# A change to a kernel

A Trainium2 kernel in Tile. Each change is traced through the code before it is run; then its result is given, and at the end why.

## The inputs

From the reference program:

~~~python
D_MODEL = 1024
BATCH = 1
SEQ = 512
DEPTH = 2
N_EVEN = (DEPTH + 1) // 2
N_ODD = DEPTH // 2
ATTN_HEADS = 4
QK_DIM = 64
V_DIM = 2 * QK_DIM
ATTN_WIDTH = ATTN_HEADS * V_DIM
Q_BLOCK = 128
LRU_WIDTH = D_MODEL // 2
LRU_HEADS = 4
LRU_HEAD_DIM = LRU_WIDTH // LRU_HEADS
CONV_WIDTH = 4
LRU_C = 8.0
LRU_MIN_RAD = 0.9
LRU_MAX_RAD = 0.999
Q_COLS = ATTN_HEADS * 2 * QK_DIM
K_COLS = ATTN_HEADS * 2 * QK_DIM
V_COLS = ATTN_WIDTH
IN_COLS = Q_COLS + K_COLS + V_COLS + 2 * LRU_WIDTH
MIX_WIDTH = ATTN_WIDTH + LRU_WIDTH
FOURIER_GROUPS = 4
FOURIER_GROUP_DIM = D_MODEL // FOURIER_GROUPS
D_FF = -(-8 * D_MODEL // (3 * 256)) * 256
EPS = 1e-6
kernel_name = 'hybrid_diffattn_rglru_fnet_encoder'
_drawn_inputs = setup_inputs
def setup_inputs(seed: int = 0) -> dict:
    key = jax.random.key(seed)
    ks = jax.random.split(key, 24)
    f32 = jnp.float32
    D = D_MODEL
    nrm = lambda k, shape, s: jax.random.normal(k, shape, f32) * s
    gain = lambda k, shape: 1.0 + 0.05 * jax.random.normal(k, shape, f32)
    rad2 = jax.random.uniform(ks[20], (N_EVEN, 2, LRU_WIDTH), f32,
                              LRU_MIN_RAD ** 2, LRU_MAX_RAD ** 2)
    a0 = jnp.sqrt(rad2)
    return {
        'x': jax.random.normal(ks[0], (BATCH, SEQ, D), f32),
        'ln_mix_pre': gain(ks[1], (DEPTH, D)),
        'ln_mix_post': gain(ks[2], (DEPTH, D)),
        'ln_ffn_pre': gain(ks[3], (DEPTH, D)),
        'ln_ffn_post': gain(ks[4], (DEPTH, D)),
        'w_in': nrm(ks[5], (N_EVEN, D, IN_COLS), D ** -0.5),
        'w_mix_out': nrm(ks[6], (N_EVEN, MIX_WIDTH, D), MIX_WIDTH ** -0.5),
        'lambda_q1': nrm(ks[7], (N_EVEN, QK_DIM), 0.1),
        'lambda_k1': nrm(ks[8], (N_EVEN, QK_DIM), 0.1),
        'lambda_q2': nrm(ks[9], (N_EVEN, QK_DIM), 0.1),
        'lambda_k2': nrm(ks[10], (N_EVEN, QK_DIM), 0.1),
        'attn_subln': gain(ks[11], (N_EVEN, V_DIM)),
        'conv_w': nrm(ks[12], (N_EVEN, CONV_WIDTH, LRU_WIDTH), CONV_WIDTH ** -0.5),
        'conv_b': nrm(ks[13], (N_EVEN, LRU_WIDTH), 0.01),
        'lru_w_a': nrm(ks[14], (N_EVEN, 2, LRU_HEADS, LRU_HEAD_DIM, LRU_HEAD_DIM), LRU_HEAD_DIM ** -0.5),
        'lru_b_a': nrm(ks[15], (N_EVEN, 2, LRU_WIDTH), 0.01),
        'lru_w_i': nrm(ks[16], (N_EVEN, 2, LRU_HEADS, LRU_HEAD_DIM, LRU_HEAD_DIM), LRU_HEAD_DIM ** -0.5),
        'lru_b_i': nrm(ks[17], (N_EVEN, 2, LRU_WIDTH), 0.01),
        'lru_lambda': jnp.log(a0) - jnp.log1p(-a0),
        'w_fourier_out': nrm(ks[18], (N_ODD, D, D), D ** -0.5),
        'w_ffn_gate': nrm(ks[19], (DEPTH, D, D_FF), D ** -0.5),
        'w_ffn_up': nrm(ks[21], (DEPTH, D, D_FF), D ** -0.5),
        'w_ffn_down': nrm(ks[22], (DEPTH, D_FF, D), D_FF ** -0.5),
    }
def setup_inputs(seed=0):
    import zlib
    import numpy as np
    out = dict(_drawn_inputs(seed))
    spreads = {}
    factors = {'lambda_q2': 5.371,
     'lambda_k2': 26.618,
     'lru_b_a': 51.938,
     'lru_b_i': 31.575,
     'lambda_q1': 64.0,
     'lambda_k1': 64.0}
    for name, (base, spread) in spreads.items():
        noise = np.random.default_rng([zlib.crc32(name.encode()), seed]).standard_normal(out[name].shape)
        drawn = base * np.exp(spread * noise) if base else spread * noise
        out[name] = __import__('jax').numpy.asarray(drawn.astype(out[name].dtype))
    for name, factor in factors.items():
        out[name] = (out[name] * factor).astype(out[name].dtype)
    return out
~~~

## The kernel

This version passes the check below.

~~~python
import math
from contextlib import ExitStack
import numpy as np
import concourse.bass as bass
import concourse.tile as tile
from concourse import mybir
from concourse._compat import with_exitstack
from concourse.masks import make_identity
F32 = mybir.dt.float32
F32R = mybir.dt.float32r
AF = mybir.ActivationFunctionType
ALU = mybir.AluOpType
AX = mybir.AxisListType
P = 128
D = 1024
S = 512
NT = S // P
KD = D // P
DFF = 2816
NF = DFF // P
HEADS = 4
QK = 64
EPS = 1e-6
LAM_INIT = 0.2
LRU_C = 8.0
NTILE = 33
NRAW = 3
@with_exitstack
def encoder_kernel(
    ctx: ExitStack,
    tc: tile.TileContext,
    x, ln_mix_pre, ln_mix_post, ln_ffn_pre, ln_ffn_post, w_in, w_mix_out,
    lambda_q1, lambda_k1, lambda_q2, lambda_k2, attn_subln, conv_w, conv_b,
    lru_w_a, lru_b_a, lru_w_i, lru_b_i, lru_lambda, w_fourier_out,
    w_ffn_gate, w_ffn_up, w_ffn_down, alibi, dft_pos, dft_ch,
    out,
):
    nc = tc.nc
    V, A, G, T = nc.vector, nc.scalar, nc.gpsimd, nc.tensor
    const = ctx.enter_context(tc.tile_pool(name="const", bufs=1))
    xpool = ctx.enter_context(tc.tile_pool(name="xpool", bufs=1))
    hpool = ctx.enter_context(tc.tile_pool(name="hpool", bufs=1))
    gpool = ctx.enter_context(tc.tile_pool(name="gpool", bufs=2))
    raws = ctx.enter_context(tc.tile_pool(name="raws", bufs=NRAW))
    tiles = ctx.enter_context(tc.tile_pool(name="tiles", bufs=NTILE))
    small = ctx.enter_context(tc.tile_pool(name="small", bufs=8))
    psum = ctx.enter_context(tc.tile_pool(name="psum", bufs=8, space=bass.MemoryType.PSUM))
    uid = [0]
    def nm(s):
        uid[0] += 1
        return f"{s}_{uid[0]}"
    def tile1k(name, dtype=F32):
        return tiles.tile([P, 1024], dtype, name=nm(name), tag="t")
    def pair(name, dtype=F32):
        t_ = tile1k(name, dtype)
        return t_[:, 0:S], t_[:, S:2 * S]
    def bank(name):
        return psum.tile([P, S], F32, name=nm(name), tag="ps")
    def sm(name, n=1):
        return small.tile([P, n], F32, name=nm(name), tag=f"sm{n}")
    def f(ap):
        return ap.bitcast(F32)
    def order_after(ins, others):
        for b in others:
            tc.add_manual_dep(
                ins.ins, b.ins.name,
                mybir.DependencyInfo(mybir.DependencyClass.NoSync, mybir.DependencyReason.DATA),
                reason="order",
            )
    sets = {"name": None, "prev": [], "cur": []}
    def act(out_, in_, func, name, **kw):
        ins = A.activation(out_, in_, func, **kw)
        if sets["name"] != name:
            sets.update(name=name, prev=sets["cur"], cur=[])
        order_after(ins, sets["prev"])
        sets["cur"].append(ins)
        return ins
    def split(hi, lo, src, lo_eng=V):
        A.copy(hi, src)
        lo_eng.tensor_tensor(out=lo, in0=src, in1=f(hi), op=ALU.subtract)
    def mm3(ps, l, r, start, stop):
        T.matmul(ps, lhsT=l[0], rhs=r[0], start=start, stop=False)
        T.matmul(ps, lhsT=l[0], rhs=r[1], start=False, stop=False)
        T.matmul(ps, lhsT=l[1], rhs=r[0], start=False, stop=stop)
    def gbc(ap, l, name, eng=G, after=None):
        g = gpool.tile([P, D], F32, name=nm(name), tag="g")
        d = eng.dma_start(g, ap[l:l + 1, :].broadcast_to([P, D]))
        if after is not None:
            order_after(d, [after])
        return g
    xt = [xpool.tile([P, D], F32, name=f"x{t}", tag=f"x{t}") for t in range(NT)]
    def load_x(t, n=1):
        for i in range(n):
            sl = slice(i * D // n, (i + 1) * D // n)
            nc.sync.dma_start(xt[t][:, sl], x[t * P:(t + 1) * P, sl])
    load_x(0, 2)
    g_pre0 = gbc(ln_mix_pre, 0, "gpre", nc.sync)
    units = []
    def unit_cols(ap, c0):
        return ("c", ap[:, c0:c0 + 256].rearrange("(kt p) f -> p kt f", p=P))
    def unit_rows(ap, r0):
        return ("r", ap[r0:r0 + 256, :].rearrange("(kt p) f -> p kt f", p=P))
    for u in (4, 5, 6, 7, "lru", 0, 2, 1, 3, 8, 9):
        if u == "lru":
            units.append(("l", None))
        else:
            units.append(unit_cols(w_in, u * 256))
    for u in (0, 2, 3, 1):
        units.append(unit_rows(w_mix_out, u * 256))
    def ffn_units(l):
        for u in range(NF // 2):
            units.append(unit_cols(w_ffn_gate[l], u * 256))
            units.append(unit_cols(w_ffn_up[l], u * 256))
        for u in range(NF // 2):
            units.append(unit_rows(w_ffn_down[l], u * 256))
    ffn_units(0)
    for u in range(4):
        units.append(unit_rows(w_fourier_out, u * 256))
    ffn_units(1)
    prepped = {}
    emitted = [0]
    consumed = [0]
    def prep_half():
        i = emitted[0]
        if i >= len(units):
            return
        kind, ap = units[i]
        halves = prepped.setdefault(i, [])
        h = len(halves)
        raw = raws.tile([P, 1024], F32, name=nm("raw"), tag="raw")
        if kind == "c":
            nc.sync.dma_start(raw.rearrange("p (k c) -> p k c", c=256), ap[:, 4 * h:4 * h + 4, :])
        elif kind == "r":
            nc.sync.dma_start(raw, ap[:, h, :])
        else:
            nc.sync.dma_start(raw.rearrange("p (dh j) -> p dh j", j=P),
                              (lru_w_a, lru_w_i)[h].rearrange("d h i j -> i (d h) j"))
        hi, lo = tile1k("whi", F32R), tile1k("wlo", F32R)
        split(hi, lo, raw)
        halves.append((hi, lo))
        if h:
            emitted[0] += 1
    def prep_one():
        prep_half()
        prep_half()
    def next_unit(ahead=3):
        i = consumed[0]
        consumed[0] += 1
        while emitted[0] <= i + ahead and emitted[0] < len(units):
            prep_one()
        return prepped.pop(i)
    def wcol(unit, kt, c0, n):
        hi, lo = unit[kt // 4]
        o = (kt % 4) * 256 + c0
        return hi[:, o:o + n], lo[:, o:o + n]
    ident = const.tile([P, P], F32, name="ident")
    make_identity(nc, ident)
    mhalf = const.tile([P, 4], F32, name="mhalf")
    V.memset(mhalf, -0.5)
    def inv_sqrt(m):
        r = sm("r")
        G.tensor_tensor(out=r, in0=m, in1=mhalf[:, 0:1], op=ALU.pow)
        return r
    def inv_rms(ssa, ssb, n):
        m0, m = sm("m"), sm("m")
        V.tensor_scalar(out=m0, in0=ssa, scalar1=n * EPS, scalar2=None, op0=ALU.add)
        V.tensor_scalar(out=m, in0=ssb, scalar1=m0, scalar2=1.0 / n, op0=ALU.add, op1=ALU.mult)
        return inv_sqrt(m)
    def pre_stats(t, junk):
        ss = [sm("ss"), sm("ss")]
        for h in range(2):
            A.activation(junk[h], xt[t][:, h * S:(h + 1) * S], AF.Square, accum_out=ss[h])
        return inv_rms(ss[0], ss[1], D)
    hn = {}
    def new_hn():
        hn["hi"] = hpool.tile([P, KD, S], F32R, name=nm("hnhi"), tag="hnhi")
        hn["lo"] = hpool.tile([P, KD, S], F32R, name=nm("hnlo"), tag="hnlo")
    def hns(kt, c0=0, n=S):
        return hn["hi"][:, kt, c0:c0 + n], hn["lo"][:, kt, c0:c0 + n]
    xn = {}
    def pre_norm(t, g):
        xs_ = pair("xn")
        r = pre_stats(t, xs_)
        for h in range(2):
            sl = slice(h * S, (h + 1) * S)
            V.scalar_tensor_tensor(out=xs_[h], in0=xt[t][:, sl], scalar=r, in1=g[:, sl], op0=ALU.mult, op1=ALU.mult)
        xn[t] = xs_
    def turn_x(t):
        for h, xh in enumerate(xn.pop(t)):
            pt = bank("pT")
            for k in range(4):
                T.transpose(pt[:, k * P:(k + 1) * P], xh[:, k * P:(k + 1) * P], ident)
            dst = slice(t * P, (t + 1) * P)
            pv = pt.rearrange("p (k c) -> p k c", c=P)
            split(hn["hi"][:, h * 4:h * 4 + 4, dst], hn["lo"][:, h * 4:h * 4 + 4, dst], pv)
    def post_norm(t, ps, g):
        ys = pair("y")
        ss = [sm("ss"), sm("ss")]
        for h in range(2):
            A.activation(ys[h], ps[h], AF.Square, accum_out=ss[h])
        r = inv_rms(ss[0], ss[1], D)
        for h in range(2):
            sl = slice(h * S, (h + 1) * S)
            y = ys[h]
            V.scalar_tensor_tensor(out=y, in0=ps[h], scalar=r, in1=g[:, sl], op0=ALU.mult, op1=ALU.mult)
            (G, V)[h].tensor_tensor(out=xt[t][:, sl], in0=xt[t][:, sl], in1=y, op=ALU.add)
    def proj_tok(ks, lhs, chunk, tail, finish, late=None, hook=None):
        ps = [[bank("pj"), bank("pj")] for _ in range(NT)]
        nk = len(ks)
        ws = {}
        ls = {}
        def w_of(i):
            if i not in ws:
                ws[i], ws[i + 1] = next_unit(3 if i + 2 < nk else 2)
            return ws[i]
        for i0 in range(0, nk - tail, chunk):
            for t in range(NT):
                for i in range(i0, i0 + chunk):
                    w = w_of(i)
                    if i not in ls:
                        ls[i] = lhs(ks[i])
                    for h in range(2):
                        mm3(ps[t][h], [a[:, t * P:(t + 1) * P] for a in ls[i]],
                            [b[:, h * S:(h + 1) * S] for b in w], i == 0, False)
                    if hook:
                        hook(i, t)
        for i in range(nk - tail, nk):
            w_of(i)
            ls[i] = lhs(ks[i])
        for t in range(NT):
            for h in range(2):
                for i in range(nk - tail, nk):
                    mm3(ps[t][h], [a[:, t * P:(t + 1) * P] for a in ls[i]],
                        [b[:, h * S:(h + 1) * S] for b in ws[i]], i == 0, i == nk - 1)
                if late and t >= 2 and h == 0:
                    late(t - 2)
            finish(t, ps[t])
        if late:
            deferred.extend((lambda: late(2), lambda: late(3)))
    deferred = []
    def col_tiles(unit_list, consume, halves):
        if halves:
            pss = [bank("pc") for _ in unit_list]
            for h in range(2):
                for (u, c), ps in zip(unit_list, pss):
                    for kt in range(KD):
                        mm3(ps[:, h * 256:(h + 1) * 256], wcol(u, kt, c, P), hns(kt, h * 256, 256), kt == 0, kt == KD - 1)
                    if deferred and (h == 1 or c == P):
                        deferred.pop(0)()
            for i, ps in enumerate(pss):
                consume(i, ps)
        else:
            for i, (u, c) in enumerate(unit_list):
                ps = bank("pc")
                for kt in range(KD):
                    mm3(ps, wcol(u, kt, c, P), hns(kt), kt == 0, kt == KD - 1)
                consume(i, ps)
    vs = []
    def make_v(t, between=None):
        ps = bank("pv")
        for j in range(2):
            if j and between:
                between()
            for kt in range(KD):
                mm3(ps[:, j * 256:(j + 1) * 256], hns(kt, t * P, P), wcol(uv[j], kt, 0, 256), kt == 0, kt == KD - 1)
        hl = pair("v", F32R)
        split(*hl, ps)
        vs.append(hl)
    new_hn()
    pre_norm(0, g_pre0)
    prep_half()
    turn_x(0)
    prep_half()
    load_x(1)
    pre_norm(1, g_pre0)
    prep_half()
    load_x(2)
    prep_half()
    load_x(3)
    uv = [next_unit(0), next_unit(0)]
    for t in range(2, NT):
        pre_norm(t, g_pre0)
    make_v(0, lambda: turn_x(1))
    turn_x(2)
    prep_one()
    make_v(1, lambda: turn_x(3))
    vecs = {}
    row0 = 0
    vrows = const.tile([P, P], F32, name="vrows")
    V.memset(vrows, 0.0)
    for name, ap in (
        ("cw", conv_w[0].rearrange("k (c p) -> (k c) p", p=P)),
        ("cb", conv_b[0].rearrange("(c p) -> c p", p=P)),
        ("ba", lru_b_a[0].rearrange("d (c p) -> (d c) p", p=P)),
        ("bi", lru_b_i[0].rearrange("d (c p) -> (d c) p", p=P)),
        ("lamv", lru_lambda[0].rearrange("d (c p) -> (d c) p", p=P)),
        ("subg", attn_subln[0].rearrange("(c p) -> c p", p=P)),
        ("g1", ln_mix_pre[1].rearrange("(c p) -> c p", p=P)),
    ):
        n = ap.shape[0]
        nc.sync.dma_start(vrows[row0:row0 + n, :], ap)
        vecs[name] = (row0, n)
        row0 += n
    lv = const.tile([P, 4, QK], F32, name="lv")
    for n, ap in enumerate((lambda_q1, lambda_k1, lambda_q2, lambda_k2)):
        nc.sync.dma_start(lv[:, n, :], ap[0:1, :].broadcast_to([P, QK]))
    uxr = [next_unit(1), next_unit(0)]
    xc, xcs = [None] * 4, [None] * 4
    vcols = const.tile([P, P], F32, name="vcols")
    cw, cb, ba, bi, lamv, subg, g1 = (vcols[:, r:r + n] for r, n in vecs.values())
    def turn_vecs():
        pvec = bank("pvec")
        T.transpose(pvec[:, 0:P], vrows, ident)
        V.tensor_copy(vcols, pvec[:, 0:P])
    xcp = [None] * 2
    def take_xr(c, ps):
        if c % 2 == 0:
            xcp[c // 2] = pair("xc")
        y = xcp[c // 2][c % 2]
        A.activation(y, ps, AF.Identity, bias=cb[:, c:c + 1], scale=cw[:, 8 + c:9 + c])
        for k, (o, i_) in ((0, (slice(2, S), slice(0, S - 2))), (1, (slice(1, S), slice(0, S - 1))), (3, (slice(0, S - 1), slice(1, S)))):
            V.scalar_tensor_tensor(out=y[:, o], in0=ps[:, i_], scalar=cw[:, k * 4 + c:k * 4 + c + 1], in1=y[:, o], op0=ALU.mult, op1=ALU.add)
        xc[c], xcs[c] = y, pair("xcs", F32R)
        split(*xcs[c], y)
    def make_xr(c):
        ps = bank("pxr")
        for kt in range(KD):
            mm3(ps, wcol(uxr[c // 2], kt, (c % 2) * P, P), hns(kt), kt == 0, kt == KD - 1)
        take_xr(c, ps)
    turn_vecs()
    make_xr(0)
    prep_one()
    make_xr(1)
    prep_one()
    lam2 = const.tile([P, 2], F32, name="lam2")
    lj = const.tile([P, QK], F32, name="lj")
    for m in range(2):
        V.tensor_tensor(out=lj, in0=lv[:, 2 * m, :], in1=lv[:, 2 * m + 1, :], op=ALU.mult)
        V.reduce_sum(out=lam2[:, m:m + 1], in_=lj, axis=AX.X)
    elam = const.tile([P, 2], F32, name="elam")
    act(elam, lam2, AF.Exp, "exp")
    nlam = const.tile([P, 1], F32, name="nlam")
    V.scalar_tensor_tensor(out=nlam, in0=elam[:, 0:1], scalar=LAM_INIT, in1=elam[:, 1:2], op0=ALU.add, op1=ALU.subtract)
    V.tensor_scalar(out=nlam, in0=nlam, scalar1=-1.0, scalar2=None, op0=ALU.mult)
    subg2 = const.tile([P, 1], F32, name="subg2")
    V.tensor_scalar(out=subg2, in0=subg, scalar1=1.0 - LAM_INIT, scalar2=None, op0=ALU.mult)
    n8 = [const.tile([P, 8], F32, name=f"n8_{i}") for i in range(6)]
    V.tensor_scalar(out=n8[0], in0=lamv, scalar1=-1.0, scalar2=None, op0=ALU.mult)
    V.tensor_tensor(out=n8[1], in0=lamv, in1=n8[0], op=ALU.max)
    act(n8[2], n8[1], AF.Exp, "exp", scale=-1.0)
    V.tensor_scalar(out=n8[3], in0=n8[2], scalar1=2.0, scalar2=None, op0=ALU.add)
    V.reciprocal(n8[3], n8[3])
    V.tensor_tensor(out=n8[3], in0=n8[2], in1=n8[3], op=ALU.mult)
    V.tensor_tensor(out=n8[4], in0=n8[3], in1=n8[3], op=ALU.mult)
    V.memset(n8[5], 2.0 / 19.0)
    for k in (17, 15, 13, 11, 9, 7, 5, 3, 1):
        V.tensor_tensor(out=n8[5], in0=n8[5], in1=n8[4], op=ALU.mult)
        V.tensor_scalar(out=n8[5], in0=n8[5], scalar1=2.0 / k, scalar2=None, op0=ALU.add)
    V.tensor_tensor(out=n8[5], in0=n8[5], in1=n8[3], op=ALU.mult)
    V.tensor_scalar(out=n8[0], in0=n8[0], scalar1=0.0, scalar2=None, op0=ALU.max)
    V.tensor_tensor(out=n8[5], in0=n8[5], in1=n8[0], op=ALU.add)
    cl = const.tile([P, 8], F32, name="cl")
    clh = const.tile([P, 8], F32, name="clh")
    V.tensor_scalar(out=cl, in0=n8[5], scalar1=-LRU_C, scalar2=None, op0=ALU.mult)
    V.tensor_scalar(out=clh, in0=cl, scalar1=0.5, scalar2=None, op0=ALU.mult)
    ulru = next_unit(0)
    gates = {}
    last_ix = [None]
    def make_gates(c):
        for d in range(2):
            g2 = pair("gate")
            for n, b_ in enumerate((ba, bi)):
                ps = bank("pg")
                o = (d * 4 + c) * P
                mm3(ps, [w[:, o:o + P] for w in ulru[n]], xcs[c], True, True)
                act(g2[n], ps, AF.Sigmoid, "sigmoid", bias=b_[:, d * 4 + c:d * 4 + c + 1])
            last_ix[0] = G.tensor_tensor(out=g2[1], in0=g2[1], in1=xc[c], op=ALU.mult)
            gates[d, c] = g2
    lru_ac = {}
    thp = {}
    def lru_decay(d, c):
        r, ix = gates[d, c]
        if d == 0:
            thp[c] = pair("th")
        j = d * 4 + c
        th = thp[c][d]
        act(th, r, AF.Tanh, "exp", scale=clh[:, j:j + 1])
        act(r, r, AF.Exp, "exp", scale=cl[:, j:j + 1])
        V.scalar_tensor_tensor(out=th, in0=r, scalar=1.0, in1=th, op0=ALU.add, op1=ALU.mult)
        V.tensor_scalar(out=r, in0=th, scalar1=1.0, scalar2=None, op0=ALU.add)
        V.scalar_tensor_tensor(out=th, in0=th, scalar=2.0, in1=th, op0=ALU.add, op1=ALU.mult)
        lru_ac[d, c] = (r, th, ix)
    hsum = [None] * 4
    def lru_root(d, c):
        a_, q, ix = lru_ac[d, c]
        act(q, q, AF.Sqrt, "sqrt", scale=-1.0)
        G.tensor_tensor(out=ix, in0=ix, in1=q, op=ALU.mult)
    def lru_scan(d, c):
        a_, q, u = lru_ac.pop((d, c))
        if d == 0:
            V.tensor_tensor_scan(out=u, data0=a_, data1=u, initial=0.0, op0=ALU.mult, op1=ALU.add)
            hsum[c] = u
        else:
            V.tensor_tensor_scan(out=u[:, ::-1], data0=a_[:, ::-1], data1=u[:, ::-1], initial=0.0, op0=ALU.mult, op1=ALU.add)
            G.tensor_tensor(out=hsum[c], in0=hsum[c], in1=u, op=ALU.add)
    qks = {}
    bias = {}
    def proj_qk(h0):
        qh = {}
        for z in range(2):
            u = next_unit(1)
            for h in (h0, h0 + 1):
                if z == 0:
                    bias[h] = tile1k("bias")
                    G.dma_start(bias[h][:, 0:896], alibi[h])
                ps = bank("pqk")
                for kt in range(KD):
                    mm3(ps, wcol(u, kt, (h - h0) * P, P), hns(kt), kt == 0, kt == KD - 1)
                    if kt == KD // 2 - 1:
                        yield
                qh[z, h] = pair("qk", F32R)
                split(*qh[z, h], ps)
                if z == 1:
                    qks[h] = (qh[0, h], qh[1, h])
                yield
    probs = {}
    sums = {}
    def scores(h, t):
        q_, k_ = qks[h]
        pr = pair("p")
        if t == 0:
            sums[h] = sm("sums", 8)
        s_ = sums[h]
        for m in range(2):
            sl = slice(m * QK, (m + 1) * QK)
            ps = bank("psc")
            mm3(ps, [a[sl, t * P:(t + 1) * P] for a in q_], [a[sl, :] for a in k_], True, True)
            mx = sm("mx")
            V.tensor_tensor_reduce(out=pr[m], in0=ps, in1=bias[h][:, 384 - t * P:384 - t * P + S],
                                   op0=ALU.add, op1=ALU.max, scale=1.0 / math.sqrt(QK), scalar=-3.0e38, accum_out=mx)
            V.tensor_scalar(out=mx, in0=mx, scalar1=-1.0, scalar2=None, op0=ALU.mult)
            act(pr[m], pr[m], AF.Exp, "exp", bias=mx, accum_out=s_[:, m * NT + t:m * NT + t + 1])
        c1 = sm("c1")
        V.reciprocal(c1, s_[:, NT + t:NT + t + 1])
        V.scalar_tensor_tensor(out=c1, in0=c1, scalar=nlam, in1=s_[:, t:t + 1], op0=ALU.mult, op1=ALU.mult)
        V.scalar_tensor_tensor(out=pr[0], in0=pr[1], scalar=c1, in1=pr[0], op0=ALU.mult, op1=ALU.add)
        probs[h, t] = pr[0]
    aT = {}
    def turn(h, t):
        a_ = probs.pop((h, t))
        if t % 2 == 0:
            aT[h] = [tile1k("aT", F32R).rearrange("p (k q) -> p k q", q=2 * P) for _ in range(2)]
        pT = bank("paT")
        for kt in range(4):
            T.transpose(pT[:, kt * P:(kt + 1) * P], a_[:, kt * P:(kt + 1) * P], ident)
        split(*[a[:, :, (t % 2) * P:(t % 2 + 1) * P] for a in aT[h]], pT.rearrange("p (k q) -> p k q", q=P))
    poT, oT, pos_, on = {}, {}, {}, {}
    def av(h, j):
        if j == 0:
            poT[h] = bank("poT")
        for kt in range(4):
            mm3(poT[h][:, j * 256:(j + 1) * 256], [b[:, h * P:(h + 1) * P] for b in vs[kt]], [a[:, kt, :] for a in aT[h]], kt == 0, kt == 3)
        if j == 1:
            oT[h] = pair("oT")
            A.copy(oT[h][0], poT[h])
    def norm_o(h):
        po = bank("po")
        for t in range(NT):
            T.transpose(po[:, t * P:(t + 1) * P], oT[h][0][:, t * P:(t + 1) * P], ident)
        o = oT[h][1]
        A.activation(o, po, AF.Square)
        m = sm("m4", 4)
        V.reduce_sum(out=m, in_=o.rearrange("p (t d) -> p t d", d=P), axis=AX.X)
        s2 = sm("s2", 4)
        V.scalar_tensor_tensor(out=s2, in0=sums[h][:, 0:NT], scalar=P * EPS, in1=sums[h][:, 0:NT], op0=ALU.mult, op1=ALU.mult)
        V.tensor_tensor(out=m, in0=m, in1=s2, op=ALU.add)
        V.tensor_scalar(out=m, in0=m, scalar1=1.0 / P, scalar2=None, op0=ALU.mult)
        r = sm("r4", 4)
        G.tensor_tensor(out=r, in0=m, in1=mhalf, op=ALU.pow)
        for t in range(NT):
            A.activation(o[:, t * P:(t + 1) * P], po[:, t * P:(t + 1) * P], AF.Copy, scale=r[:, t:t + 1])
        on[h] = o
    mixT = [None] * 8
    def turn_o(h):
        pT = bank("pmT")
        for t in range(NT):
            T.transpose(pT[:, t * P:(t + 1) * P], on[h][:, t * P:(t + 1) * P], ident)
        hi, lo = mixT[h] = pair("mx", F32R)
        A.activation(hi, pT, AF.Copy, scale=subg2)
        V.scalar_tensor_tensor(out=lo, in0=pT, scalar=subg2, in1=f(hi), op0=ALU.mult, op1=ALU.subtract)
    yg = [None] * 4
    ygp = [None] * 2
    def proj_yg():
        for c in range(4):
            if c % 2 == 0:
                u = next_unit(1)
                ygp[c // 2] = pair("yg")
            ps = bank("pyg")
            for kt in range(KD):
                mm3(ps, wcol(u, kt, (c % 2) * P, P), hns(kt), kt == 0, kt == KD - 1)
                if kt == KD // 2 - 1:
                    yield
            if c < 3:
                A.copy(ygp[c // 2][c % 2], ps)
                ps = ygp[c // 2][c % 2]
            yg[c] = ps
            yield
    def take_yg(c):
        y = ygp[c // 2][c % 2]
        act(y, yg[c], AF.Gelu_apprx_tanh, "gelu")
        V.tensor_tensor(out=y, in0=y, in1=hsum[c], op=ALU.mult)
        mixT[4 + c] = pair("mx", F32R)
        split(*mixT[4 + c], y)
    fill = proj_qk(0)
    make_xr(2)
    make_gates(0)
    make_xr(3)
    make_gates(1)
    make_v(2)
    prep_one()
    make_gates(2)
    make_gates(3)
    lru = [(d, c) for c in range(4) for d in range(2)]
    for dc in lru:
        lru_decay(*dc)
    make_v(3)
    for _ in fill:
        pass
    for dc in lru:
        lru_root(*dc)
    steps = [(h, t) for h in range(HEADS) for t in range(NT)]
    n = len(steps)
    def finish_step(i):
        if 0 <= i - 2 < n and steps[i - 2][1] % 2:
            av(steps[i - 2][0], steps[i - 2][1] // 2)
        if 0 <= i - 1 < n:
            turn(*steps[i - 1])
        if 0 <= i - 3 < n and steps[i - 3][1] == NT - 1:
            norm_o(steps[i - 3][0])
        if 0 <= i - 5 < n and steps[i - 5][1] == NT - 1:
            turn_o(steps[i - 5][0])
    for i in range(n):
        scores(*steps[i])
        if i % 8 == 0:
            fill = proj_qk(2) if i == 0 else proj_yg()
        next(fill)
        if 2 * i < len(lru):
            lru_scan(*lru[2 * i])
            lru_scan(*lru[2 * i + 1])
        finish_step(i)
    for c in range(4):
        take_yg(c)
    drain = iter(range(n, n + 5))
    def drain_hook(i, t):
        if True:
            for j in drain:
                finish_step(j)
                break
    def ffn(l, after, tail, hook=None):
        gated = [None] * NF
        def consume(i, ps, u):
            fc = 2 * u + (i % 2)
            if i < 2:
                if i == 0:
                    gated[fc], gated[fc + 1] = pair("gated")
                act(gated[fc], ps, AF.Silu, "silu")
            else:
                V.tensor_tensor(out=gated[fc], in0=gated[fc], in1=ps, op=ALU.mult)
        for u in range(NF // 2):
            ug = next_unit(3 if u else 1)
            uu = next_unit(3 if u else 0)
            col_tiles([(ug, 0), (ug, P), (uu, 0), (uu, P)], lambda i, ps, u=u: consume(i, ps, u), u == 0)
        g = gbc(ln_ffn_post, l, "gpost")
        def lhs(k):
            hl = pair("gs", F32R)
            split(*hl, gated[k])
            return hl
        def finish(t, ps):
            post_norm(t, ps, g)
            after(t)
        proj_tok(range(NF), lhs, 2, tail, finish, hook=hook)
    g_post0 = gbc(ln_mix_post, 0, "gpost", after=last_ix[0])
    g_fpre0 = gbc(ln_ffn_pre, 0, "gpre", after=last_ix[0])
    new_hn()
    def fin0(t, ps):
        post_norm(t, ps, g_post0)
        pre_norm(t, g_fpre0)
    proj_tok((0, 1, 4, 5, 6, 7, 2, 3), lambda k: mixT[k], 2, 6, fin0, turn_x, drain_hook)
    xs = [None] * NT
    def pre_norm_tok(t):
        r = pre_stats(t, pair("junk"))
        hi = hn["hi"][:, 2 * t:2 * t + 2, :].rearrange("p a b -> p (a b)")
        lo = hn["lo"][:, 2 * t:2 * t + 2, :].rearrange("p a b -> p (a b)")
        A.activation(hi, xt[t], AF.Copy, scale=r)
        V.scalar_tensor_tensor(out=lo, in0=xt[t], scalar=r, in1=f(hi), op0=ALU.mult, op1=ALU.subtract)
        xs[t] = (hi, lo)
    first = [True]
    def after0(t):
        if first[0]:
            first[0] = False
            new_hn()
        pre_norm_tok(t)
    posT = []
    def load_dft(i, t):
        if i in (8, 10) and t == 0:
            for k in (i - 8, i - 7):
                hi, lo = pair("pos", F32R)
                G.dma_start(hi, dft_pos[0, k * P:(k + 1) * P, :])
                G.dma_start(lo, dft_pos[1, k * P:(k + 1) * P, :])
                posT.append((hi, lo))
    ffn(0, after0, 6, load_dft)
    chT = []
    for n in range(2):
        w = tile1k("ch", F32R)
        G.dma_start(w, dft_ch[n])
        chT.append(w)
    def ch(kt, z, c):
        o = (kt * 2 + z) * 256 + c * P
        return [w[:, o:o + P] for w in chT]
    uts, ups = [None] * 8, {}
    def pos_dft(c, ks):
        if c not in ups:
            ups[c] = bank("put")
        for k in ks:
            mm3(ups[c], [a[:, c * P:(c + 1) * P] for a in xs[k]], posT[k], k == 0, k == 3)
        if ks[-1] == 3:
            hi, lo = pair("u", F32R)
            A.activation(hi, ups[c], AF.Copy, scale=g1[:, c:c + 1])
            V.scalar_tensor_tensor(out=lo, in0=ups[c], scalar=g1[:, c:c + 1], in1=f(hi), op0=ALU.mult, op1=ALU.subtract)
            uts[c] = (hi, lo)
    for c in range(6):
        pos_dft(c, (0, 1, 2))
    for c in range(6):
        pos_dft(c, (3,))
    for c in (6, 7):
        pos_dft(c, (0, 1, 2, 3))
    fT = [None] * 8
    for grp in range(4):
        ut = uts[2 * grp:2 * grp + 2]
        for i in range(2):
            pe, po = bank("pe"), bank("po")
            for kt in range(2):
                mm3(pe[:, 0:258], ch(kt, 0, i), [a[:, 0:258] for a in ut[kt]], kt == 0, kt == 1)
            for kt in range(2):
                mm3(po[:, 0:256], ch(kt, 1, i), [a[:, 256:512] for a in ut[kt]], kt == 0, kt == 1)
            e, y = pair("e")
            A.copy(e[:, 0:258], pe[:, 0:258])
            V.tensor_copy(y[:, 0:257:256], e[:, 0:257:256])
            V.tensor_tensor(out=y[:, 1:256], in0=e[:, 1:256], in1=po[:, 1:256], op=ALU.subtract)
            V.tensor_tensor(out=y[:, 511:256:-1], in0=e[:, 1:256], in1=po[:, 1:256], op=ALU.add)
            fT[2 * grp + i] = pair("f", F32R)
            split(*fT[2 * grp + i], y)
    g_post1 = gbc(ln_mix_post, 1, "gpost")
    g_fpre1 = gbc(ln_ffn_pre, 1, "gpre")
    new_hn()
    def fin1(t, ps):
        post_norm(t, ps, g_post1)
        pre_norm(t, g_fpre1)
    proj_tok(range(8), lambda k: fT[k], 2, 6, fin1, turn_x)
    def after1(t):
        for h in range(2):
            nc.sync.dma_start(out[t * P:(t + 1) * P, h * S:(h + 1) * S], xt[t][:, h * S:(h + 1) * S])
    ffn(1, after1, 4)
_INS = ['x', 'ln_mix_pre', 'ln_mix_post', 'ln_ffn_pre', 'ln_ffn_post', 'w_in', 'w_mix_out',
        'lambda_q1', 'lambda_k1', 'lambda_q2', 'lambda_k2', 'attn_subln', 'conv_w', 'conv_b',
        'lru_w_a', 'lru_b_a', 'lru_w_i', 'lru_b_i', 'lru_lambda', 'w_fourier_out',
        'w_ffn_gate', 'w_ffn_up', 'w_ffn_down']
_SQUEEZE = {'x', 'w_in', 'w_mix_out', 'lru_w_a', 'lru_w_i', 'w_fourier_out'}
def _parts(a):
    def r12(v):
        m, e = np.frexp(v)
        return np.ldexp(np.rint(m * 4096.0) / 4096.0, e)
    hi = r12(a)
    lo = r12(a - hi)
    return np.stack([hi, lo]).astype(np.float32)
def _constants():
    p = np.arange(P)[:, None]
    u = np.arange(896)[None, :]
    slopes = 2.0 ** (-8.0 * np.arange(1, HEADS + 1) / HEADS)
    alibi = (-math.sqrt(QK) * slopes[:, None, None] * np.abs(p - (u - 384))).astype(np.float32)
    s = np.arange(S)
    ang = 2.0 * np.pi * ((s[:, None] * s[None, :]) % S) / S
    pos = np.empty((S, S))
    pos[:, :256] = np.cos(ang[:, :256])
    pos[:, 256] = np.cos(ang[:, 256])
    pos[:, 257:] = np.sin(ang[:, 1:256])
    pos /= math.sqrt(S)
    c = np.arange(256)
    angc = 2.0 * np.pi * ((c[:, None] * c[None, :]) % 256) / 256
    chm = np.stack([np.cos(angc), np.sin(angc)]) / 16.0
    chm = chm.reshape(2, 2, P, 256).transpose(2, 1, 0, 3).reshape(P, 1024)
    return {'alibi': alibi, 'dft_pos': _parts(pos), 'dft_ch': _parts(chm)}
def kernel(**inputs):
    import concourse.bacc as _bacc
    import concourse.tile as _tile
    from concourse.bass_utils import run_bass_kernel_spmd as _run
    nc = _bacc.Bacc("TRN2", target_bir_lowering=False, num_devices=1)
    arrays, args = {}, []
    given = {}
    for name in _INS:
        a = np.ascontiguousarray(inputs[name])
        if name in _SQUEEZE:
            a = a.reshape(a.shape[1:])
        given[name] = a
    given.update(_constants())
    for name, a in given.items():
        arrays[f"in_{name}_dram"] = a
        args.append(nc.dram_tensor(f"in_{name}_dram", a.shape, mybir.dt.from_np(a.dtype), kind="ExternalInput").ap())
    args.append(nc.dram_tensor("out_0_dram", (S, D), F32, kind="ExternalOutput").ap())
    with _tile.TileContext(nc) as tc:
        encoder_kernel(tc, *args)
    r = _run(nc, [arrays], core_ids=[0])
    return r.results[0]["out_0_dram"].reshape(1, S, D)
~~~

## The check

Each version is built for the chip and then run in the instruction-level simulator with its race detector on. The run must end, and the outputs must be finite and agree with the reference within bounds. A version can fail by a data race, a semaphore race, a deadlock, NaN or inf, wrong values, a read of memory that it has not written, or a refusal by the build. The simulator fills memory that was never written with NaN and refuses most reads of bytes that still belong to an earlier tile. Tile gives a tile its slot at its first write; tiles of one tag take their slots in the order in which the code first writes them, while other ready work may be reordered; a deadlock over slots is found when the kernel is built. The race detector takes semaphore waits and drains, with what follows from them, as order. Queue order serves between TensorE's matmuls and transposes, except in the row-tile case below; on another engine it does not order a compute instruction's write after an earlier compute instruction's read, whatever the distance. It also counts as data races, when nothing orders them, two engines on one PSUM bank and 32-partition quadrant, reads included; two matmuls from different row tiles of one tiling mode into one bank and quadrant; and two Pool instructions in which different Q7 cores both read or both write the same 16 partitions, the cores being counted from each operand's start partition. A wait on an engine's compute instruction covers its earlier compute instructions. Most reads of SBUF or PSUM bytes last written under another tensor's name are refused, padding included.

## Change 1, to the kernel above

~~~diff
--- before.py
+++ after.py
@@ -223,15 +223,18 @@
                         mm3(ps[t][h], [a[:, t * P:(t + 1) * P] for a in ls[i]],
                             [b[:, h * S:(h + 1) * S] for b in w], i == 0, False)
                     if hook:
-                        hook(i, t)
+                        hook()
         for i in range(nk - tail, nk):
             w_of(i)
-            ls[i] = lhs(ks[i])
         for t in range(NT):
             for h in range(2):
                 for i in range(nk - tail, nk):
+                    if i not in ls:
+                        ls[i] = lhs(ks[i])
                     mm3(ps[t][h], [a[:, t * P:(t + 1) * P] for a in ls[i]],
                         [b[:, h * S:(h + 1) * S] for b in ws[i]], i == 0, i == nk - 1)
+                    if hook:
+                        hook()
                 if late and t >= 2 and h == 0:
                     late(t - 2)
             finish(t, ps[t])
@@ -548,14 +551,15 @@
             lru_scan(*lru[2 * i])
             lru_scan(*lru[2 * i + 1])
         finish_step(i)
-    for c in range(4):
-        take_yg(c)
-    drain = iter(range(n, n + 5))
-    def drain_hook(i, t):
-        if True:
-            for j in drain:
-                finish_step(j)
-                break
+    count = [0]
+    def drain():
+        stage = {1: n, 4: n + 1, 6: n + 2, 11: n + 4}.get(count[0])
+        if stage:
+            finish_step(stage)
+        if count[0] in (2, 5):
+            for c in ((0, 1), (2, 3))[count[0] // 5]:
+                take_yg(c)
+        count[0] += 1
     def ffn(l, after, tail, hook=None):
         gated = [None] * NF
         def consume(i, ps, u):
@@ -585,7 +589,7 @@
     def fin0(t, ps):
         post_norm(t, ps, g_post0)
         pre_norm(t, g_fpre0)
-    proj_tok((0, 1, 4, 5, 6, 7, 2, 3), lambda k: mixT[k], 2, 6, fin0, turn_x, drain_hook)
+    proj_tok((0, 1, 4, 5, 6, 7, 2, 3), lambda k: mixT[k], 2, 6, fin0, turn_x, drain)
     xs = [None] * NT
     def pre_norm_tok(t):
         r = pre_stats(t, pair("junk"))
@@ -601,13 +605,15 @@
             new_hn()
         pre_norm_tok(t)
     posT = []
-    def load_dft(i, t):
-        if i in (8, 10) and t == 0:
-            for k in (i - 8, i - 7):
-                hi, lo = pair("pos", F32R)
-                G.dma_start(hi, dft_pos[0, k * P:(k + 1) * P, :])
-                G.dma_start(lo, dft_pos[1, k * P:(k + 1) * P, :])
-                posT.append((hi, lo))
+    calls = [0]
+    def load_dft():
+        calls[0] += 1
+        k = len(posT)
+        if k < 4 and calls[0] >= 32 + 4 * k:
+            hi, lo = pair("pos", F32R)
+            G.dma_start(hi, dft_pos[0, k * P:(k + 1) * P, :])
+            G.dma_start(lo, dft_pos[1, k * P:(k + 1) * P, :])
+            posT.append((hi, lo))
     ffn(0, after0, 6, load_dft)
     chT = []
     for n in range(2):
~~~

### Trace

1. The hunks in order.
- `proj_tok` main loop: `hook(i, t)` becomes `hook()`. The call place is the same, once per (t, i).
- `proj_tok` tail: `ls[i] = lhs(ks[i])` moves from before the t loop to the first use inside it, and `hook()` runs after every tail `mm3`. This touches tag "t" tiles for gs, and whatever the hook touches.
- After the score loop: the four `take_yg` calls and `drain_hook` go. `drain()` with `count` runs finish_step(n), n+1, n+2, n+4 at counts 1, 4, 6, 11 and take_yg at counts 2 and 5. This touches `mixT`, tag "t" and PSUM tag "ps" (8 slots).
- The mix-out `proj_tok` call passes `drain`.
- `load_dft` now works by number of calls: one pos pair at each of calls 32, 36, 40, 44. This touches tag "t" and `posT`.

2. Hook signature. `drain()` and `load_dft()` take no arguments. The fin1 call and `ffn(1, after1, 4)` pass no hook. `count[0]` is a list cell, so no local rebinding arises. `n` is read from the enclosing function at call time. It was set by `n = len(steps)` = 16, and the next rebinding, `for n in range(2)`, stands after `ffn(0, ...)`. `stage` is 16, 17, 18 or 20, all truthy.

3. Is finish_step(19) needed? For i = 19: i-2 = 17, i-1 = 18 and i-3 = 16 are all outside `< n`; i-5 = 14 gives steps[14] = (3, 2), and 2 is not NT-1. Step 19 emits nothing, so leaving it out loses nothing.
The others:
- 16: turn(3,3), since i-1 = 15, and turn_o(2), since i-5 = 11 is (2,3).
- 17: av(3,1), since i-2 = 15 has t = 3.
- 18: norm_o(3), since i-3 = 15.
- 20: turn_o(3), since i-5 = 15.
The order turn, av, norm_o, turn_o is kept.

4. Are the mixT entries present when read? With nk = 8 and tail = 6 the main loop runs only i0 = 0, with i = 0, 1 and ks = 0, 1. mixT[0] and mixT[1] come from finish_step(8) and finish_step(13-1 = 12)... checked: turn_o(0) needs i-5 = 3, so i = 8; turn_o(1) needs i-5 = 7, so i = 12. Both are in the score loop.
The main loop makes 8 hook calls, counts 0 to 7. Count 1 gives mixT[2]. Count 2 takes index `2 // 5` = 0, so channels 0, 1, giving mixT[4], mixT[5]. Count 5 takes index 1, so channels 2, 3, giving mixT[6], mixT[7].
The tail at t = 0, h = 0 reads i = 2 (mixT[4]) then calls count 8; i = 3, count 9; i = 4, count 10; i = 5 (mixT[7]), count 11, which runs turn_o(3) and sets mixT[3]; i = 6 reads mixT[2]; i = 7 reads mixT[3]. In Python order every entry exists just in time, so no None is indexed.

5. PSUM slots. Every `bank()` is [P, 512] F32, 2 KiB, one bank, tag "ps", 8 slots. A slot is taken at first write, in code order. `ps = [[bank("pj"), bank("pj")] ...]` therefore takes its eight slots as `mm3` first writes each. The hook sits inside the i loop after both h, so the counts map as: 0 = (t0,i0), 1 = (t0,i1), 2 = (t1,i0), 3 = (t1,i1), 4 = (t2,i0), 5 = (t2,i1), 6 = (t3,i0), 7 = (t3,i1).
Carried in on entry: poT[3], first written by av(3,0) in finish_step(15), since i-2 = 13 is (3,1); and yg[3], left in PSUM because `if c < 3` copies only c = 0 to 2. Two banks are live.
- Count 0: pj00, pj01, so 4 live.
- Count 1: paT and pmT pass through and are read out by split and activation; each is the 5th or 6th bank.
- Count 2: pj10, pj11 make 6 live. take_yg(0), (1) read SBUF copies.
- Count 4: pj20, pj21 make 8 live (6 pj, poT[3], yg[3]). av(3,1) writes the second half of poT[3], already slotted; `A.copy(oT[h][0], poT[h])` then frees it. 7 live.
- Count 5: take_yg(3) reads yg[3] by `act(y, yg[c], ...)`, freeing it. 6 live.
- Before count 6: the matmuls at t = 3, i = 0 first write pj30 and pj31. 8 live, all of them pj.
- Count 6: finish_step(18) calls norm_o(3), whose `po = bank("po")` is first written by `T.transpose(po[:, ...])`. That is a ninth bank.

6. Can any of the eight pj banks be released before po is written? A pj bank is last read in `finish(t, ps[t])`, through post_norm's Square activation and `scalar_tensor_tensor`. For t = 0 those reads depend on tail matmuls up to i = 7, whose lhs is mixT[3]. mixT[3] is written by turn_o(3), which transposes `on[3]`, which norm_o(3) writes from `po`. The banks of t = 1, 2, 3 likewise accumulate i = 7 with mixT[3].
So po waits for a pj release, and every pj release waits for po. The cycle is closed by data, not by a heuristic.

7. Could the scheduler escape by writing po before pj30/pj31? Tiles of one tag are first written in code order, and pj30 and pj31 come before po in the code. Other work may move, but not this order. The earlier code ran step 18 at its third hook call, (t1,i0), with four pj banks taken, and step 20 at the fifth, (t2,i0), with six; there po and pmT had slots. The delay to count 6 removes that.
Count 11's turn_o(3) would also ask for a bank (pmT) with all eight pj live, since none finishes before t = 0 ends. It is a second instance of the same cycle, even if norm_o had found a slot.

8. Remaining places. In ffn(0), nk = 22, tail = 6, chunk = 2 give 64 main calls. Calls 32, 36, 40, 44 each load one pos pair, so posT reaches length 4 before pos_dft reads it, and tail calls do nothing. posT holds pairs in k order 0 to 3, hi from `dft_pos[0]`, lo from `dft_pos[1]`; operands are as before. load_dft uses no PSUM. The lazy lhs in the tail only moves each gs split to after all tail weights; `gated[k]` is still written earlier. No added fault is shown there, though the "t" slot total is not formed.

9. Weighing. Stage arithmetic, mixT order and dft counting hold. The PSUM cycle of steps 5 to 7 is certain on every schedule: eight pj accumulators own all eight banks when norm_o(3) asks for po, and none can end without mixT[3]. It is met at build time, before any value or race check. The forecast is a deadlock over slots.

Verdict before the run: it deadlocks (chance of passing: 3 in 100).

### Result

The version deadlocked.

~~~text
DeadlockException: Deadlock detected!
Tile gpost_640_3925 (needed by I-3926, InstDMACopy from kernel.py::87) is waiting for a slot of tag 'g' of pool 'gpool' (bufs=2); all of that tag's slots are held by gpost_335_1889, gpre_336_1891.
Tile po_373_2030 (needed by I-2031, InstMatmult from kernel.py::472) is waiting for a slot of tag 'ps' of pool 'psum' (bufs=8); all of that tag's slots are held by pj_339_1895, pj_340_1896, pj_341_1897, pj_342_1898, pj_343_1899, pj_344_1900, pj_345_1901, pj_346_1902.
Tile raw_461_2617 (needed by I-2618, InstDMACopy from kernel.py::132) is waiting for a slot of tag 'raw' of pool 'raws' (bufs=3); all of that tag's slots are held by raw_452_2599, raw_455_2605, raw_458_2611.
If the tiles on a line above must be live at the same time, raise bufs= for their tag or give some of them another tag.
  line 716, in kernel: with _tile.TileContext(nc) as tc:
~~~

## Trying a fix

Trace steps 5 to 7 found it: `po_373_2030` is norm_o(3)'s bank at count 6, and holders `pj_339` to `pj_346` are the eight accumulators. Count 11's `pmT` repeats the slip. Both must be first written before pj30, so by count 5, with av(3,1) still ahead of norm_o(3).

~~~diff
--- before.py
+++ after.py
@@ -554,5 +554,5 @@
     count = [0]
     def drain():
-        stage = {1: n, 4: n + 1, 6: n + 2, 11: n + 4}.get(count[0])
+        stage = {1: n, 3: n + 1, 4: n + 2, 5: n + 4}.get(count[0])
         if stage:
             finish_step(stage)
~~~

At count 4 six pj, yg[3] and po make eight banks once poT[3] is copied out. At count 5 po's release leaves a slot for pmT, and take_yg(3) frees yg[3], so pj30 and pj31 find room. Tag "t" peaks near 33 when the first `w_of` of the mix-out `proj_tok` has prepped its weights, as before, then falls. The hidden risk is the lazy gs order in ffn(0): about 27 tiles before the tail splits and 30 after, within 33. Chance of passing: 88 in 100.

The patched version passed the check.

The run confirms that norm_o(3) at count 4 and turn_o(3) at count 5 find banks and that the lazy `lhs` calls pass; no run tested those calls alone or confirms the tag "t" counts. The patch cures the fault, though the patched version was not run on a chip. It gives up the drain step in the tail. "By count 5" holds only for this loop order: if `proj_tok` opened its last banks later, a later call would still come before pj30.

## Why change 1 failed

The rule that decides the case is that tiles of one tag take their slots at first write, in code order. It comes from the stated check. An accumulator opened early keeps its bank until it has been read out after its last matmul, and work that this matmul depends on, if its banks are first written after the accumulator's, has to find them among the rest. Before the change, the hook ran finish_step(18) with four accumulator banks open and finish_step(20) with six, so both had room.

On a chip. The build stops while the instructions are being ordered, so no program exists and nothing reaches a chip.

The trace in hindsight. Steps 5 to 7 decided it, and the recount agrees. Both runs fit step 7's reading of the first-write order. Step 7's second instance, the delayed turn_o(3), was not reached by itself in any run, and the patched version does not have it, since it runs that step with six accumulator banks open. The "t" total that step 8 left unformed is not named in the message. The patched version keeps the moved `lhs` calls and passed, but their effect alone was not run.

To carry over. When work interleaved into a matmul loop is moved to a later call, recount the live PSUM banks at that call. If none is free, check whether at least one of them can be released without that work's result.
